# A change to a kernel

A Trainium2 kernel in raw Bass. Each change is traced through the code before it is run; then its result is given, and at the end why.

## The inputs

From the reference program:

~~~python
D_MODEL = 2048
BATCH = 1
SEQ = 256
DEPTH = 2
GRID_W = 64
CTX_LEN = 256
Q_BLOCK = 128
ROPE_THETA = 10000.0
EPS = 1e-6
ALPHA = (2 * DEPTH) ** 0.25
BETA = (8 * DEPTH) ** -0.25
N_EVEN = (DEPTH + 1) // 2
N_ODD = DEPTH // 2
CONV_WIDTH = D_MODEL // 2
CONV_SIZE = 3
MLA_HEADS = D_MODEL // 256
MLA_Q_RANK = 512
MLA_KV_RANK = 512
MLA_NOPE = 128
MLA_ROPE = 64
MLA_V = 128
MIX_EVEN = CONV_WIDTH + MLA_HEADS * MLA_V
EVEN_IN = 3 * CONV_WIDTH + MLA_Q_RANK + MLA_KV_RANK + MLA_ROPE + MIX_EVEN
GQA_HEAD_DIM = 128
GQA_HEADS = D_MODEL // GQA_HEAD_DIM
GQA_KV_HEADS = GQA_HEADS // 4
GQA_GROUP = GQA_HEADS // GQA_KV_HEADS
MIX_ODD = GQA_HEADS * GQA_HEAD_DIM
ODD_IN = MIX_ODD + 2 * GQA_KV_HEADS * GQA_HEAD_DIM + MIX_ODD
D_MIX = D_MODEL
GLA_W = D_MIX // 4
GDN_W = D_MIX // 4
DIFF_W = D_MIX // 2
GLA_HEADS = 4
GLA_DV = GLA_W // GLA_HEADS
GLA_DK = GLA_DV // 2
GLA_RANK = 16
GLA_TAU = 16.0
GDN_HEADS = 4
GDN_D = GDN_W // GDN_HEADS
CONV_K = 4
DIFF_HEADS = 4
CHUNK = 64
def setup_inputs(seed=0):
    out = dict(first_inputs(seed))
    for name, value in second_inputs(seed + 1).items():
        if name != "x":
            out[name + "_2"] = value
    return out
def setup_inputs(seed=0):
    import zlib
    import numpy as np
    out = dict(_drawn_inputs(seed))
    spreads = {}
    factors = {'ctx': 8.0,
     'c_ctx': 3.923,
     'b_mod': 8.0,
     'a_q_norm': 8.0,
     'a_w_qb': 8.0,
     'a_kv_norm': 8.0,
     'a_w_kvb': 3.843,
     'c_q_norm': 8.0,
     'c_k_norm': 8.0,
     'norm_w_2': 3.267,
     'b_ada_2': 3.562,
     'gla_b_lr_2': 8.0,
     'gla_norm_w_2': 8.0,
     'gdn_norm_w_2': 6.489,
     'diff_q_norm_w_2': 8.0,
     'diff_k_norm_w_2': 8.0,
     'diff_norm_w_2': 7.708}
    for name, (base, spread) in spreads.items():
        noise = np.random.default_rng([zlib.crc32(name.encode()), seed]).standard_normal(out[name].shape)
        drawn = base * np.exp(spread * noise) if base else spread * noise
        out[name] = __import__('jax').numpy.asarray(drawn.astype(out[name].dtype))
    for name, factor in factors.items():
        out[name] = (out[name] * factor).astype(out[name].dtype)
    return out
~~~

## The kernel

This version passes the check below. Parts that the changes do not touch are left out, as marked.

~~~python
from contextlib import ExitStack, contextmanager
import numpy as np
import concourse.bass as bass
from concourse import mybir
ALU = mybir.AluOpType
ACT = mybir.ActivationFunctionType
F32 = mybir.dt.float32
F32R = mybir.dt.float32r
I32 = mybir.dt.int32
U32 = mybir.dt.uint32
AX = mybir.AxisListType
P = 128
D = 2048
KT = D // P
SEQ = 256
CTX = 256
T = SEQ + CTX
DEPTH = 2
GRID_W = 64
EPS = 1e-6
ALPHA = (2 * DEPTH) ** 0.25
CONV_W = D // 2
CT = CONV_W // P
RANK = 512
RT = RANK // P
MLA_H = 8
ROPE_D = 64
MLA_DQ = P + ROPE_D
GQA_H = 16
GQA_KV = 4
GLA_H = 4
GLA_DK = 64
GLA_TAU = 16.0
GLR = 16
GDN_H = 4
DIFF_H = 4
CHUNK = 64
NCH = SEQ // CHUNK
LAM_INIT = [0.8 - 0.6 * float(np.exp(-0.3 * l)) for l in range(DEPTH)]
BW = 256
LEAD = 2
RAW, HALF = 4, 3
SHIFT_SCALE = 16
A_TILES = 49
X_PIECES, X_PIECE = 8, 1024
PHASES = [("ac_in", A_TILES), ("ax_in", A_TILES), ("ac_out", 16), ("ax_out", 16), ("cc_in", 8), ("cx_in", 40),
          ("c_out", 16), ("s_in2", 60), ("s_out2", 16), ("s_in3", 60), ("s_out3", 16)]
FIRST = {}
_b = 0
for _name, _n in PHASES:
    FIRST[_name] = (_b, _n)
    _b += _n
TILES = _b
class Tile:
    def __init__(self, q):
        self.q = q
        self.slot, self.up, self.bank = q % RAW, q % HALF, q % 2
        self.fill = 16 * (q // RAW + 1)
        self.split = self.done = q + 1
        self.uses = q // 2 + 1
        self.reuse = q - RAW + 1
def tile_of(phase, j):
    return Tile(FIRST[phase][0] + j)
VALUE_TILES = {"cc_in": range(4, 8), "cx_in": range(4, 8), "s_in2": [4, 5, 6, 7] + list(range(44, 52)),
               "s_in3": [4, 5, 6, 7] + list(range(44, 52))}
VALUE_NO = {}
for _name, _js in VALUE_TILES.items():
    for _j in _js:
        VALUE_NO[FIRST[_name][0] + _j] = len(VALUE_NO)
MOD_BLOCKS = [(0, j) for j in range(16, 24)] + [(1, j) for j in range(16)] + [(1, j) for j in range(16, 24)] + \
             [(2, j) for j in range(24)] + [(3, j) for j in range(24)]
GEMV_BLOCKS = 24
GEMV_UNITS = 8 * GEMV_BLOCKS
POOL_BLOCKS = MOD_BLOCKS[GEMV_BLOCKS:]
POOL_UNITS = 4 * len(POOL_BLOCKS)
# ... lines 76 to 84 stand in the diff
        tiles += [q] * (by(q) - len(tiles))
    assert len(tiles) == total
    return tiles
GEMV_TILE, POOL_TILE = unit_tiles(gemv_units_by, GEMV_UNITS), unit_tiles(pool_units_by, POOL_UNITS)
GEMV_AT, GEMV_COLS_AT, MOD_COLS_AT = {}, {}, {}
for _m in range(GEMV_UNITS):
    GEMV_AT.setdefault(max(GEMV_TILE[_m] - 2, 1), []).append(_m)
for _n in range(GEMV_BLOCKS):
    GEMV_COLS_AT[max(GEMV_TILE[8 * _n + 7] - 2, 1) + 1] = _n
for _p in range(len(POOL_BLOCKS)):
    _q = POOL_TILE[4 * _p + 3] - 1
    while _q in MOD_COLS_AT or _q in VALUE_NO or _q + 1 in GEMV_COLS_AT:
        _q += 1
    MOD_COLS_AT[_q] = _p
def own_bank(q):
    return any(FIRST[n][0] <= q < FIRST[n][0] + FIRST[n][1]
               for n in ("ac_out", "ax_out", "cc_in", "c_out", "s_out2", "s_out3"))
def columns_before(phase):
    return sum(q + 1 < FIRST[phase][0] for q in MOD_COLS_AT)
ROWS = {}
for _tile, _items in enumerate([
    [("b_mod", 96)],
    [("b_ada_2", 96), ("ln_g", 32)],
    [("ln_b", 32), ("norm_w_2", 32), ("a_q_norm", 4), ("a_kv_norm", 4), ("a_conv_w", 24),
     ("diff_lambda_2", 8), ("c_q_norm", 1), ("c_k_norm", 1), ("gla_norm_w_2", 2), ("gdn_norm_w_2", 2)],
    [("gdn_conv_w_2", 96), ("diff_q_norm_w_2", 2), ("diff_k_norm_w_2", 2), ("diff_norm_w_2", 4),
     ("gla_b_lr_2", 4)],
]):
    _at = _tile * P
    for _name, _n in _items:
        ROWS[_name] = (_at, _n)
        _at += _n
ROW_TILES = 4
def shape_constants():
    eye = np.eye(P, dtype=np.float32)
    def rotation(dim, group):
        r = np.zeros((P, P), np.float32)
        for g in range(0, dim, group):
            for i in range(group // 2):
                r[g + i, g + group // 2 + i] = -1.0
                r[g + group // 2 + i, g + i] = 1.0
        return r.T
    def tables(dim):
        rows, cols = np.arange(SEQ) // GRID_W, np.arange(SEQ) % GRID_W
        half = dim // 4
        inv = np.float32(10000.0) ** (-np.arange(half, dtype=np.float32) / np.float32(half))
        ang = np.zeros((P, SEQ), np.float32)
        for g, pos in enumerate((rows, cols)):
            a = pos.astype(np.float32)[None, :] * inv[:, None]
            ang[g * 2 * half:g * 2 * half + half] = a
            ang[g * 2 * half + half:(g + 1) * 2 * half] = a
        return np.cos(ang).astype(np.float32), np.sin(ang).astype(np.float32)
    s, c = np.arange(P)[:, None], np.arange(P)[None, :]
    same = (s // CHUNK) == (c // CHUNK)
    parts = {
        "ident": eye,
        "rot64": rotation(P, ROPE_D // 2),
        "rot128g": rotation(P, P // 2),
        "rot128": rotation(P, P),
        "incl": (same & (s <= c)).astype(np.float32),
        "causal": np.where(c <= s, 0.0, -1e30).astype(np.float32),
    }
    for lev in range(6):
        m = 1 << lev
        parts[f"level{lev}"] = ((s // (2 * m) == c // (2 * m)) & (s % (2 * m) < m) & (c % (2 * m) >= m)).astype(np.float32)
    parts["pick"] = np.zeros((P, 16), np.float32)
    parts["pick"][:, 7] = 1.0
    parts["keep"] = np.tile((np.arange(SEQ) % CHUNK != 0).astype(np.float32), (P, 1))
    parts["cos64"], parts["sin64"] = tables(ROPE_D)
    for table in (parts["cos64"], parts["sin64"]):
        table[ROPE_D:, 0:P] = table[0:ROPE_D, P:SEQ]
    parts["cos128"], parts["sin128"] = tables(P)
    parts["group_sum"] = (np.arange(P)[:, None] % 32 == np.arange(3)[None, :]).astype(np.float32)
    half = P // 2
    inv = np.float32(10000.0) ** (-np.arange(half, dtype=np.float32) / np.float32(half))
    parts["inv_freq"] = np.concatenate([inv, inv])[:, None].astype(np.float32)
    where, at = {}, 0
    for name, a in parts.items():
        where[name] = (at, a.shape[1])
        at += a.shape[1]
# ... lines 165 to 306 left out
def build(nc, io, out):
    with ExitStack() as ctx:
# ... lines 309 to 314 left out
        with ExitStack() as first:
            X, H, M, S, ring, E = [first.enter_context(nc.sbuf_tensor(name, shape, F32)) for name, shape in big]
# ... lines 317 to 325 left out
        mod = sb("mod", [P, 288])
# ... lines 327 to 534 left out
        X_STEPS = {"a_in": 0, "ac_out": 16, "ax_out": 20, "cc_in": 24, "cx_in": 28, "c_out": 32, "s_in2": 36,
                   "s_out2": 40, "s_in3": 44, "s_out3": 48}
# ... lines 537 to 540 left out
        def _(sp):
# ... lines 542 to 565 left out
            def load(tl, wv, col):
# ... lines 567 to 575 left out
                if tl.q == FIRST["ac_out"][0] + 4:
# ... lines 577 to 667 left out
        def _(act):
# ... lines 669 to 778 left out
            for s, phase in enumerate(("ac_in", "ax_in")):
                q0 = FIRST[phase][0]
# ... lines 781 to 848 left out
            for phase, chain in (("ac_out", Pace(turn_y())), ("ax_out", Pace(norm(0, XH, H_hi)))):
                for j in range(16):
                    upper(FIRST[phase][0] + j + LEAD)
# ... lines 852 to 857 left out
            def read_kv(phase, j):
                tl = tile_of(phase, j)
                first = SEQ if phase == "cc_in" else 0
                if j < 4:
                    result(tl, K1[:, j, first:first + SEQ])
                else:
                    result(tl, vtmp1[j % 2])
            def values_kv(phase, j):
                if j in VALUE_TILES[phase]:
                    t0 = 2 if phase == "cc_in" else 0
                    values(FIRST[phase][0] + j, V1[:, t0:t0 + 2, (j - 4) * P:(j - 3) * P])
            chain = Pace(norm(1, X256, M2))
            for j in range(8):
                if j:
                    read_kv("cc_in", j - 1)
                upper(FIRST["cc_in"][0] + j + LEAD)
# ... lines 874 to 934 left out
            for j in range(40):
                if j:
                    read_c(j - 1)
                upper(FIRST["cx_in"][0] + j + LEAD)
# ... lines 939 to 953 left out
            for j in range(16):
                upper(FIRST["c_out"][0] + j + LEAD)
# ... lines 956 to 991 left out
            for l in (2, 3):
# ... lines 993 to 1144 left out
                def values_s(j):
                    if 4 <= j < 8:
                        values(FIRST[ph][0] + j, GV[:, :, (j - 4) * P:(j - 3) * P])
                    elif 44 <= j < 52:
                        if j == 44:
                            after_p("y5_1", l)
                        values(FIRST[ph][0] + j, AV[:, :, (j - 44) * P:(j - 43) * P])
                chain = Pace(mixers())
                for j in range(60):
                    if j:
                        read_s(j - 1)
                    upper(FIRST[ph][0] + j + LEAD)
# ... lines 1157 to 1174 left out
                for j in range(16):
                    upper(FIRST[f"s_out{l}"][0] + j + LEAD)
# ... lines 1177 to 1188 left out
        def _(v):
# ... lines 1190 to 1349 left out
            for s, phase in enumerate(("ac_in", "ax_in")):
                q0 = FIRST[phase][0]
# ... lines 1352 to 1444 left out
            for phase, x, s, chain in (("ac_out", XH, 1, Pace(turn_y())), ("ax_out", X256, 0, Pace(norm(0, XH, H_hi)))):
                for j in range(16):
# ... lines 1447 to 1451 left out
                    lower(FIRST[phase][0] + j + LEAD)
                    mod_event(FIRST[phase][0] + j)
# ... lines 1454 to 1457 left out
            for j in range(8):
                chain.upto(2 * j)
                lower(FIRST["cc_in"][0] + j + LEAD)
                mod_event(FIRST["cc_in"][0] + j)
# ... lines 1462 to 1540 left out
            for j in range(40):
# ... lines 1542 to 1546 left out
                mod_event(FIRST["cx_in"][0] + j)
                chain.upto(2 * j)
                lower(FIRST["cx_in"][0] + j + LEAD)
# ... lines 1550 to 1555 left out
            def gains(l):
                nw, at = ROWS["norm_w_2"][0] + KT * (l - 2), MOD_AT[l]
                V(v.tensor_tensor(mod[:, at + KT:at + 2 * KT], mod[:, at + KT:at + 2 * KT], pcol[:, nw:nw + KT], ALU.mult))
# ... lines 1559 to 1574 left out
            for j in range(16):
                if j:
                    added("c_out", j - 1, X256, MOD_AT[1] + 2 * (2 * KT + j - 1))
                lower(FIRST["c_out"][0] + j + LEAD)
                mod_event(FIRST["c_out"][0] + j)
                if j == 4:
                    gains(2)
# ... lines 1582 to 1612 left out
            for l in (2, 3):
# ... lines 1614 to 1883 left out
                        diag = sc[:, :, tt * P:(tt + 1) * P]
                        V(v.tensor_tensor(diag, diag, cast(con("causal"), (P, 2, P)), ALU.add))
                        V(v.tensor_reduce(small[:, c:c + 2], sc[:, :, 0:n], AX.X, ALU.max))
                        rq = small[:, 32 + tt * 8 + 2 * (u // 2):34 + tt * 8 + 2 * (u // 2)]
                        step(VS, v.scalar_tensor_tensor(out=small[:, c + 2:c + 4], in0=small[:, c:c + 2], scalar=-1.0, in1=rq,
                                                    op0=ALU.mult, op1=ALU.mult), f"nm{u}", l)
                    def combine(u):
                        n, c = (u % 2 + 1) * P, 10 * (u % 2)
                        after_a(f"exp{u}", l)
                        V(v.reciprocal(small[:, c + 6:c + 8], small[:, c + 4:c + 6]))
                        V(v.tensor_scalar(small[:, c + 7:c + 8], small[:, c + 7:c + 8], small[:, 55:56], -1.0,
                                          ALU.mult, ALU.mult))
                        pp = df["P"][u % 2]
                        V(v.tensor_scalar(pp[:, 0, 0:n], pp[:, 0, 0:n], small[:, c + 6:c + 7], None, ALU.mult))
                        step(VS, v.scalar_tensor_tensor(out=pp[:, 0, 0:n], in0=pp[:, 1, 0:n], scalar=small[:, c + 7:c + 8],
                                                    in1=pp[:, 0, 0:n], op0=ALU.mult, op1=ALU.add), f"p{u}", l)
                    for u in range(9):
                        yield SLOT["attn"] + u
                        if u < 8:
                            top2(u)
                        if u:
                            combine(u - 1)
                    yield SLOT["diff_o"] + 1
                    head_rows(no + 5, f"diff{l}", df["rows8"], A[3][:, 0:SEQ], 1.0 / (2 * P),
                              more=1.0 - LAM_INIT[L])
                    yield SLOT["diff_obc"]
                    after_p("diff_obc", l)
                    o4 = df["o"].rearrange("p (h t) c -> p h t c", t=2)
                    for t in range(2):
                        for i in range(2):
                            V.mark(v.scalar_tensor_tensor(out=o4[:, 2 * i:2 * i + 2, t, :], in0=A_heads[:, 2 * i:2 * i + 2, :],
                                                          scalar=prm("diff_norm_w_2", 2 * L + t),
                                                          in1=o4[:, 2 * i:2 * i + 2, t, :], op0=ALU.mult, op1=ALU.mult))
                    V.settle()
                def conv(j):
                    results_read(v, ph, 8 + j)
                    if 12 * L + j >= 2:
                        v.wait_ge(conv_out, 12 * L + j - 1)
                    for tap in range(4):
                        w = prm("gdn_conv_w_2", 48 * L + 12 * tap + j)
                        src = DC[:, j, tap:tap + SEQ]
                        if tap == 0:
                            V(v.tensor_scalar(CA[:, j % 2, :], src, w, None, ALU.mult))
                        else:
                            ins = v.scalar_tensor_tensor(out=CA[:, j % 2, :], in0=src, scalar=w, in1=CA[:, j % 2, :],
                                                         op0=ALU.mult, op1=ALU.add)
                            if tap == 3:
                                ins.then_inc(conv_in, 1)
                            else:
                                V(ins)
                def attention_out(i):
                    ins = v.tensor_tensor(XH[:, 8 + 4 * i:12 + 4 * i, :], XH[:, 8 + 4 * i:12 + 4 * i, :],
                                          df["o"][:, 4 * i:4 * i + 4, :], ALU.mult)
                    if i == 0:
                        V(ins)
                    else:
                        step(VS, ins, "diff_m", l)
                        V.settle()
                    v.sem_inc(x_full, 1)
                def gated(g):
                    results_read(v, ph, 36 + g)
                    v.tensor_tensor(XH[:, g, :], XH[:, g, :], gt[g % 2], ALU.mult).then_inc(gate_used, 1)
                chain = Pace(mixers())
                for j in range(60):
                    if 37 <= j < 45:
                        gated(j - 37)
                    mod_event(FIRST[ph][0] + j)
                    chain.upto(2 * j)
                    lower(FIRST[ph][0] + j + LEAD)
                    if 10 <= j < 22:
                        conv(j - 10)
                    chain.upto(2 * j + 1)
                    if j == 57:
                        chain.upto(1000)
                        v.wait_ge(gate_used, 8 * (L + 1) + 2)
                        v.sem_inc(x_full, 2)
                        results_read(v, ph, 54, 55)
                        attention_out(0)
                for i in range(4):
                    low_part(X_STEPS[f"s_out{l}"] + i, quarter(MR256, i), quarter(XH, i), quarter(HR256, i))
# ... lines 1964 to 1976 stand in the diff
        def _(pe):
            pe.wait_ge(const_in, 48)
            pe.wait_ge(crow_in, 48)
            pe.transpose(A[1][:, 0:3 * KT], crow, ident[0:3 * KT, 0:3 * KT]).then_inc(crow_t, 1)
            pe.wait_ge(rows_in, 16 * len(ROWS))
            for t in range(ROW_TILES):
                ins = pe.transpose(A[0][:, t * P:(t + 1) * P], prow[:, t, :], ident)
            ins.then_inc(par_t, 1)
            pe.wait_ge(act_ready, 3)
            pe.wait_ge(g_own, 3)
            def grouped_columns(bank, at, rows, signal):
                for t in range(2):
                    ins = pe.matmul(bank[:, at + 3 * t:at + 3 * t + 3], rows[:, t * P:(t + 1) * P], con("group_sum"),
                                    start=True, stop=True)
                ins.then_inc(signal, 1)
            for b in range(SHIFT_SCALE):
                pe.wait_ge(first_full[b % 4], 16 * (b // 4 + 1))
                if b >= 2:
                    pe.wait_ge(first_rows, b - 1)
                for k in range(KT):
                    o = 32 * (k % 4)
                    ins = pe.matmul(G[2 * (b % 2)][o:o + 32, 0:BW], act_in[:, k, :], wide(b % 4)[:, k, :],
                                    start=(k < 4), stop=(k >= KT - 4))
                ins.then_inc(first_done, 1)
                pe.wait_ge(first_rows, b + 1)
                if b >= 2:
                    pe.wait_ge(first_used, b - 1)
                grouped_columns(A[2 + b % 2], 0, mod_rows[b % 2], first_cols)
                if b == 1:
                    pe.wait_ge(x_in, 32)
                    pe.wait_ge(par_c, 1)
                    for k in range(KT):
                        if k >= 2:
                            pe.wait_ge(x_c, k - 1)
                        for t in range(4):
                            ins = pe.transpose(A[k % 2][:, t * P:(t + 1) * P], xrow[:, t, k * P:(k + 1) * P], ident)
                        ins.then_inc(x_t, 1)
            def gemv_units(units):
                for m in units:
                    n, u = divmod(m, 8)
                    pe.wait_ge(gemv_full[m % 3], 16 * (m // 3 + 1))
                    if u == 0:
                        if n == 0:
                            pe.wait_ge(first_used, SHIFT_SCALE)
                        else:
                            pe.wait_ge(gemv_rows, n)
                    for i in range(2):
                        k = 2 * u + i
                        o = 32 * (k % 4)
                        ins = pe.matmul(A[3][o:o + 32, 0:BW], act_in[:, k, :], gemv_unit(m)[:, i, :],
                                        start=(k < 4), stop=(k >= KT - 4), skip_group_check=True)
                    ins.then_inc(gemv_used, 1)
            def after_first_half(q):
                if q in GEMV_COLS_AT:
                    n, tl = GEMV_COLS_AT[q], Tile(q - 1)
                    pe.wait_ge(gemv_rows, n + 1)
                    pe.wait_ge(bank_free[tl.bank], tl.uses + 1)
                    grouped_columns(G[tl.bank], BW, gemv_rows_at, gemv_cols)
                gemv_units(GEMV_AT.get(q, ()))
                if q - 1 in MOD_COLS_AT:
                    p = MOD_COLS_AT[q - 1]
                    tl = Tile(q - 1)
                    pe.wait_ge(pool_used, 4 * p + 4)
                    if own_bank(q):
                        bank = A[3]
                        pe.wait_ge(pool_out, p)
                    else:
                        bank = G[tl.bank]
                        pe.wait_ge(bank_free[tl.bank], tl.uses + 1)
                    for t in range(2):
                        ins = pe.transpose(bank[:, t * P:(t + 1) * P], mod_rows[p % 2][:, t * P:(t + 1) * P], ident)
                    ins.then_inc(pool_cols, 1)
                if q - 1 in VALUE_NO:
                    tl = Tile(q - 1)
                    pe.wait_ge(bank_free[tl.bank], tl.uses + 1)
                    src = value_source(q - 1)
                    for t in range(2):
                        ins = pe.transpose(G[tl.bank][:, SEQ + t * P:SEQ + (t + 1) * P], src[:, t * P:(t + 1) * P], ident)
                    ins.then_inc(v_turned, 1)
            def value_source(q):
                if q < FIRST["s_in2"][0]:
                    phase = "cc_in" if q < FIRST["cx_in"][0] else "cx_in"
                    return vtmp1[(q - FIRST[phase][0]) % 2]
                phase = "s_in2" if q < FIRST["s_in3"][0] else "s_in3"
                return gt[(q - FIRST[phase][0]) % 2]
# ... lines 2062 to 2084 left out
            def product(phase, hi, lo, x_no, chain=None):
                for j in range(FIRST[phase][1]):
                    q = FIRST[phase][0] + j
# ... lines 2088 to 2209 left out
            def four_sums(bank, four, first, last):
                for g in range(4):
                    ins = pe.matmul(bank[32 * g:32 * g + 32, 0:SEQ], mean[:, 0:32], four[:, g, :], start=first, stop=last,
# ... lines 2213 to 2233 left out
            def gqa():
# ... lines 2235 to 2260 left out
                for n in range(34):
# ... lines 2262 to 2292 left out
                    if n >= 2:
                        m, h_ = n - 2, (n - 2) // 2
                        after_a(f"c{m}")
                        if m == 0:
                            for j in VALUE_TILES["cx_in"]:
                                pe.wait_ge(v_out, VALUE_NO[FIRST["cx_in"][0] + j] + 1)
# ... lines 2299 to 2346 left out
            for l in (2, 3):
# ... lines 2348 to 2350 left out
                def mixers():
# ... lines 2352 to 2389 left out
                    for j in (4, 5, 6, 7):
                        pe.wait_ge(v_out, VALUE_NO[FIRST[ph][0] + j] + 1)
# ... lines 2392 to 2570 left out
                    def values2(u):
                        h, tt = u // 2, u % 2
                        after_a(f"pt{u}", l)
                        if tt == 0:
                            pe.wait_ge(v_out, VALUE_NO[FIRST[ph][0] + 45 + 2 * h] + 1)
# ... lines 2576 to 2623 left out
~~~

## The check

Each version is built for the chip and then run in the instruction-level simulator with its race detector on. The run must end, and the outputs must be finite and agree with the reference within bounds. A version can fail by a data race, a semaphore race, a deadlock, NaN or inf, wrong values, a read of memory that it has not written, or a refusal by the build. The simulator fills memory that was never written with NaN and refuses most reads of bytes that still belong to an earlier tile.

## Change 1, to the kernel above

~~~diff
--- before.py
+++ after.py
@@ -76,9 +76,11 @@
 def gemv_units_by(q):
     begin = [10 + 11 * n // 3 for n in range(GEMV_BLOCKS + 1)]
     return sum(min(8, max(0, -(-8 * (q + 1 - a) // (b - a)))) for a, b in zip(begin, begin[1:]))
+PAUSED = [FIRST[_name][0] + _j for _name in ("s_in2", "s_in3") for _j in [*range(-4, 2), *range(9, 25)]]
 def pool_units_by(q):
     first = max(0, min(q, 97) - 7)
-    return min(POOL_UNITS, first + 2 * max(0, q - 97) // 3)
+    working = max(0, q - 97) - sum(97 < p <= q for p in PAUSED)
+    return min(POOL_UNITS, first + 18 * working // 25)
 def unit_tiles(by, total):
     tiles = []
     for q in range(TILES):
@@ -1964,13 +1966,13 @@
                     if i == 0:
                         results_read(v, ph, 58, 59)
                         attention_out(1)
-                if l == 2:
-                    gains(3)
                 for j in range(16):
                     if j:
                         added(f"s_out{l}", j - 1, X256, MOD_AT[l] + 2 * KT + j - 1)
                     lower(FIRST[f"s_out{l}"][0] + j + LEAD)
                     mod_event(FIRST[f"s_out{l}"][0] + j)
+                    if l == 2 and j == 11:
+                        gains(3)
                 added(f"s_out{l}", 15, X256, MOD_AT[l] + 2 * KT + 15)
                 results_read(v, f"s_out{l}", 14, 15)
         @block.tensor
~~~

### Trace

1. The diff, in order.
- Hunk 1 adds `PAUSED` and replaces the tail of `pool_units_by`. It moves `POOL_TILE` and `MOD_COLS_AT`, and so the tiles at which `pool_used`, `pool_cols`, `pool_out`, `mod_rows[p % 2]`, `A[3]` and `G` serve pool blocks.
- Hunk 2 moves `gains(3)`, an in-place multiply on `mod`, from before the `s_out2` loop to after `mod_event` at j = 11.

2. Phase starts: ac_out 98, ax_out 114, cc_in 130, cx_in 138, c_out 178, s_in2 194, s_out2 254, s_in3 270, s_out3 330; `TILES` = 346. `FIRST` is filled before `PAUSED` reads it. The paused tiles are 190..195, 203..218, 266..271 and 279..294, 44 in all.

3. Does the count still reach `POOL_UNITS`? 80 blocks less 24 leave 56, so 224 units. At q = 97 the count is 90. The other 134 need `18 * working // 25` >= 134, so working = 187, first met at q = 97 + 44 + 187 = 328. The count never falls, since each q adds 0 or 1 to `working`. `assert len(tiles) == total` holds.

4. Are layer 2's columns in time for `gains(2)` at tile 182? Its scale blocks are p = 16..23. Block 23 ends when N = 6, w = 9, q = 106. Its gate block p = 31 needs N = 38, w = 53, q = 150, before s_out2. Both close.

5. Are layer 3's scale columns complete at the new `gains(3)`? They are p = 40..47. Block 47 needs 192 units: 102 past 90, w = 142. After s_in2's 22 pauses q = 97 + 22 + 142 = 261, so `MOD_COLS_AT` has 260. At the old place, after tile 253, this would have been too early. The new call follows `mod_event(265)`, five tiles after that event. The event is in the same vector stream, and its `tensor_reduce` passes through `V` before the next statement; the store into `mod` that follows it is covered by the waits of the tiles between. The move closes this question.

6. Does anything need the gained columns before j = 11? The s_out2 loop reads `MOD_AT[2] + 2 * KT + j - 1`, layer 2's gate. `gains(3)` writes `MOD_AT[3] + KT` up to `2 * KT`, which is disjoint. Layer 3's norm needs X after `added(..., 15, ...)`, later on the same queue. The vector operation itself is unchanged.

7. Layer 3's gate is p = 48..55. Block 55 ends at 328, so its event is 327, before the s_out3 reads from tile 331. The last events are 310, 322, 323 and 327: p = 53 starts at 315 and slides past value tiles 314..321 to 322, and p = 54 slides to 323.

8. Do new events fall at a phase seam, where PE takes `A[3]` or waits on the next phase's input? From N = 54 they are 171 (p = 35), 177, 183, 188, then 202 (slid from 200), 221, 227, 232, 246, 247, 249, 255, 260, 272, 278, 299, 304, and the four of step 7. For the seam at 177 the old formula gave 2 * 81 // 3 = 54 at q = 178, so it also had event 177, with `own_bank(178)` true. The block number, 35 against 36, needs correcting.

9. Correction: 54 past 90 is 144 units, p = 35, so new p = 35 ends at w = 75, q = 172, and event 177 is p = 36 (N = 58, w = 81). The old rule placed p = 35 at 177. The location is the same and only the parity differs; PE waits `pool_used` >= 4p + 4 and `pool_out` >= p with the actual p. No event falls at 193, 253, 269 or 329.

10. Events 246 and 247 are new neighbours. Block 43 ends at 239, and 238 slides over values 238..245 to 246; block 44 slides from 243 to 247. They use `mod_rows[1]` and `mod_rows[0]`, and opposite G banks by tile parity. Each transpose waits `bank_free[tl.bank]` >= `tl.uses + 1`. Neither coincides with a value transpose, since the placement loop excludes `VALUE_NO`.

11. Can Pool overwrite `mod_rows[1]` before PE reads it at tile 247? Block 45's first unit has N = 91, w = 127, tile 246, one tile earlier than the read. The old slid event (p = 46 at 246) had block 48 starting at 252. Pool's guard and the load schedule are in omitted lines. If Pool waits on `pool_cols`, it only lags: block 45 is first demanded at PE tile 250, after tile 247. No printed line shows the wait missing, so this stays the open risk.

12. The tensor waits are written in p, and `columns_before("s_in3")` recomputes from `MOD_COLS_AT`: events up to 260 give 48, exactly the blocks through layer 3's scale. For s_in2 it gives 39, above the 24 through layer 2's scale.

13. No fault is established. The riskiest access is the delayed read of `mod_rows[1]` at tile 247 beside block 45. PE's side is closed by `pe.wait_ge(pool_used, 4 * p + 4)`, and Pool's side is unseen. The `gains(3)` read is closed by its place after `mod_event(265)`. The forecast is a pass.

Verdict before the run: it passes the check (chance of passing: 77 in 100).

### Result

The version passed the check. It also gave the right result on a Trainium2 chip.

## Why change 1 passed

A near version read memory that it had not written, or went out of bounds:

~~~text
RuntimeError: Attempt to read data for sbuf tensor mod (id: 25) accessed memory that's partially uninitialized
~~~

From that version to this one:

~~~diff
--- before.py
+++ after.py
@@ -1967,6 +1967,4 @@
                         results_read(v, ph, 58, 59)
                         attention_out(1)
-                if l == 2:
-                    gains(3)
                 for j in range(16):
                     if j:
@@ -1974,4 +1972,6 @@
                     lower(FIRST[f"s_out{l}"][0] + j + LEAD)
                     mod_event(FIRST[f"s_out{l}"][0] + j)
+                    if l == 2 and j == 11:
+                        gains(3)
                 added(f"s_out{l}", 15, X256, MOD_AT[l] + 2 * KT + 15)
                 results_read(v, f"s_out{l}", 14, 15)
~~~

The place most likely to break is `gains(3)`. It multiplies `mod[:, at + KT:at + 2 * KT]` in place, so all 16 scale columns of layer 3 must already be written. They come from pool blocks p = 40..47.

Under the old rate, block 47's entry in `MOD_COLS_AT` was tile 249, before the end of s_in2 at 253, so the old placement was safe. The new rate with `PAUSED` puts block 46 at 255 and block 47 at 260.

The near version has the same new rate but calls `gains(3)` after `mod_event(253)`, ahead of the s_out2 loop. Blocks 46 and 47, the last four of the 16 columns, are then likely the unwritten part. This fits the message, which names `mod` as "partially uninitialized" but not the instruction.

The passing version calls it at `if l == 2 and j == 11:`, after `mod_event(265)`. All s_in3 work comes later, and the s_out2 loop reads only layer 2's gate columns, so nothing printed uses the gained columns earlier.

The rule, that memory must be written before it is read, comes from the message and the check. The tile numbers come from the code. The body of `mod_event` is not printed. The chip result was also right.

The trace in hindsight. The deciding step is 5: block 47 needs 102 units past 90, w = 142, tile 261, event 260, and the old place after 253 was "too early". The near version's run confirms that. Recounting gives 255 for block 46 and 260 for block 47, as listed in step 8. Step 9 only settles the block number that step 8 left open.

Step 5's "passes through `V`" rests on the left-out `mod_event`, and step 6's order for layer 3's norm on left-out lines. Step 11 left Pool's guard on `mod_rows[1]` open. The simulator pass with the race detector finds no race there in that run, but shows no guard line. Step 13 ranks that doubt above the `gains(3)` read, which proved the sharper risk.

To carry over. When a change slows or pauses the schedule that produces parameter columns, recompute the tile at which the last needed block lands, and compare it with every in-place use of the whole range, not just with the total count.
